# A change to a kernel

A Trainium2 kernel in raw Bass for eight cores. Each change is traced through the code before it is run; then its result is given, and at the end why.

## The inputs

From the reference program:

~~~python
D_MODEL = 1024
BATCH = 8
SEQ = 2048
DEPTH = 1
CTX_LEN = 256
GRID_W = 64
CHUNK = 64
EPS = 1e-6
RET_HEADS = 4
RET_DK = 256
RET_DV = 512
RET_QK = RET_HEADS * RET_DK
RET_V = RET_HEADS * RET_DV
ROPE_THETA = 10000.0
ROPE_FREQS = RET_DK // 4
SSD_INNER = 2 * D_MODEL
SSD_HEADDIM = 64
SSD_HEADS = SSD_INNER // SSD_HEADDIM
SSD_GROUPS = 8
SSD_HPG = SSD_HEADS // SSD_GROUPS
SSD_STATE = 128
SSD_BC = SSD_GROUPS * SSD_STATE
SSD_CONV_W = 5
SSD_CONV_DIM = SSD_INNER + 2 * SSD_BC
SSD_NORM_GROUP = SSD_INNER // SSD_GROUPS
N_BRANCH = 2
IN_SIZES = (RET_QK, RET_QK, RET_V, RET_V, SSD_INNER, SSD_CONV_DIM, 2 * SSD_HEADS, N_BRANCH * D_MODEL)
IN_OFFSETS = tuple(int(o) for o in np.cumsum(IN_SIZES)[:-1])
IN_DIM = int(sum(IN_SIZES))
def setup_inputs(seed: int = 0) -> dict:
    key = jax.random.key(seed)
    ks = jax.random.split(key, 20)
    nrm = lambda k, shape, scale: jax.random.normal(k, shape, jnp.float32) * scale
    x = nrm(ks[0], (BATCH, SEQ, D_MODEL), 1.0)
    c = nrm(ks[1], (BATCH, D_MODEL), 1.0)
    ctx = nrm(ks[2], (BATCH, CTX_LEN, D_MODEL), 1.0)
    c_ctx = nrm(ks[3], (D_MODEL,), 1.0)
    w_mod = nrm(ks[4], (DEPTH, D_MODEL, 3 * D_MODEL), 0.5 * D_MODEL ** -0.5)
    b_mod = nrm(ks[5], (DEPTH, 3 * D_MODEL), 0.02)
    norm_pre_w = 1.0 + nrm(ks[6], (DEPTH, D_MODEL), 0.02)
    norm_post_w = 1.0 + nrm(ks[7], (DEPTH, D_MODEL), 0.02)
    w_in = nrm(ks[8], (DEPTH, D_MODEL, IN_DIM), D_MODEL ** -0.5)
    gamma0 = 1.0 - 2.0 ** (-5.0 - np.arange(RET_HEADS))
    ret_decay = (jnp.asarray(np.log(gamma0 / (1.0 - gamma0)), jnp.float32)[None, None, :]
                 + nrm(ks[9], (DEPTH, 2, RET_HEADS), 0.1))
    ret_gn_w = 1.0 + nrm(ks[10], (DEPTH, RET_V), 0.02)
    ssd_conv_w = nrm(ks[11], (DEPTH, SSD_CONV_W, SSD_CONV_DIM), SSD_CONV_W ** -0.5)
    ssd_conv_b = nrm(ks[12], (DEPTH, SSD_CONV_DIM), 0.02)
    dt0 = jnp.exp(jax.random.uniform(ks[13], (DEPTH, 2, SSD_HEADS), jnp.float32,
                                     float(np.log(1e-3)), float(np.log(1e-1))))
    ssd_dt_bias = dt0 + jnp.log(-jnp.expm1(-dt0))
    ssd_a_log = jnp.log(jax.random.uniform(ks[14], (DEPTH, 2, SSD_HEADS), jnp.float32, 1.0, 16.0))
    ssd_D = 1.0 + nrm(ks[15], (DEPTH, SSD_HEADS), 0.1)
    ssd_norm_w = 1.0 + nrm(ks[16], (DEPTH, SSD_INNER), 0.02)
    w_ret_o = nrm(ks[17], (DEPTH, RET_V, D_MODEL), RET_V ** -0.5)
    w_ssd_o = nrm(ks[18], (DEPTH, SSD_INNER, D_MODEL), SSD_INNER ** -0.5)
    w_out = nrm(ks[19], (DEPTH, D_MODEL, D_MODEL), D_MODEL ** -0.5)
    return {'x': x, 'c': c, 'ctx': ctx, 'c_ctx': c_ctx, 'w_mod': w_mod, 'b_mod': b_mod,
            'norm_pre_w': norm_pre_w, 'norm_post_w': norm_post_w, 'w_in': w_in,
            'ret_decay': ret_decay, 'ret_gn_w': ret_gn_w, 'ssd_conv_w': ssd_conv_w,
            'ssd_conv_b': ssd_conv_b, 'ssd_dt_bias': ssd_dt_bias, 'ssd_a_log': ssd_a_log,
            'ssd_D': ssd_D, 'ssd_norm_w': ssd_norm_w, 'w_ret_o': w_ret_o, 'w_ssd_o': w_ssd_o,
            'w_out': w_out}
~~~

## The kernel

This version passes the check below. Parts that the changes do not touch are left out, as marked.

~~~python
import numpy as np
import ml_dtypes
from contextlib import ExitStack
import concourse.bass as bass
import concourse.mybir as mybir
from concourse.bass_utils import run_bass_kernel_spmd
F32 = mybir.dt.float32
BF16 = mybir.dt.bfloat16
AF = mybir.ActivationFunctionType
ALU = mybir.AluOpType
EPS = 1e-6
NTOK = 2304
# ... lines 13 to 18 left out
class Counts:
# ... lines 20 to 33 left out
    def step(self, name, *key):
        s, b = self.base(name)
        self.n[b] += 1
        self.seen[(name,) + key] = (name, self.n[b])
        return s, 1
# ... lines 39 to 43 left out
    def at(self, name, *key):
        return self.sem(name), self.table.get((name,) + key, (name, 1))[1]
    def slot(self, name, slot, *key):
        s, b = self.base(name + str(slot))
        self.n[b] += 16
        self.seen[(name,) + key] = (name + str(slot), self.n[b])
        return s, 16
# ... lines 51 to 53 left out
def emit_program(table):
# ... lines 55 to 82 left out
    w_in_v = w_in_d.rearrange("(kc p) n -> p kc n", p=128)
# ... lines 84 to 86 left out
    with ExitStack() as st:
        ct = Counts(nc, st, table)
        uid = [0]
        def sb(name, shape, dt, stack=st):
            uid[0] += 1
            return stack.enter_context(nc.sbuf_tensor("s%d_%s" % (uid[0], name), list(shape), dt))
        ps_all = st.enter_context(nc.psum_tensor("ps_all", [128, 4096], F32))
        def bank(i, n=1):
            return ps_all[:, i * 512:(i + n) * 512]
# ... lines 96 to 112 left out
        bwd_tiles = [1, 0] + list(range(17, 2, -1))
# ... lines 114 to 228 left out
        def stage_r(ph):
# ... lines 230 to 257 left out
            units = [("kc", 0)] + [("k", 0, b, t) for b in range(4) for t in range(2)] + [("v", 0, t) for t in range(18)]
# ... lines 259 to 290 left out
            def on_pe():
# ... lines 292 to 345 left out
                def back_state(h, s):
# ... lines 347 to 357 left out
                def fwd_state(h, c):
                    if c < 0:
                        pe.wait_ge(*ct.at("sbu", h, 6))
                    else:
                        pe.wait_ge(*ct.at("sfu", h, c - 1))
                    state(h, "sfm", c, c, [Kf[:, 2 * c + 2 + kt, :] for kt in range(2)], 2)
# ... lines 364 to 537 left out
            def on_dve():
# ... lines 539 to 565 left out
                def fwd_update(h, c):
                    dve.wait_ge(*ct.at("sfm", h, c))
                    if c < 0:
                        dve.wait_ge(*ct.at("Sb", h, 7))
                        dve.tensor_copy(out=S32[:], in_=bank(2, 2)).then_inc(*ct.step("sfu", h, c))
                    else:
                        dve.wait_ge(*ct.at("Sf", h, c))
                        dve.scalar_tensor_tensor(out=S32[:], in0=S32[:], scalar=g256[:, h:h + 1], in1=bank(2, 2), op0=ALU.mult, op1=ALU.add).then_inc(*ct.step("sfu", h, c))
# ... lines 574 to 641 left out
            def on_pool():
                def weights(h, u):
                    if h > 0:
                        pool.wait_ge(*ct.at("rproj", (("k", h - 1, 3, 1), ("q", h - 1, 3, 1), ("v", h - 1, 17), ("g", h - 1, 15))[u]))
                    c0 = (1024 + h * 256, h * 256, 2048 + h * 512, 4096 + h * 512)[u]
                    pool.dma_start(out=wR[u][:], in_=w_in_v[:, :, c0:c0 + (256 if u < 2 else 512)]).then_inc(*ct.slot("wr", u, h, u))
# ... lines 648 to 698 left out
        def stage_p(ph):
            wdt = sb("wdt", [128, 8, 64], BF16, ph)
            ssdc = sb("ssdc", [128, NC_SSD], F32, ph)
            identf = sb("identfP", [128, 128], F32, ph)
# ... lines 703 to 793 left out
            def on_dve():
# ... lines 795 to 802 left out
                dve.scalar_tensor_tensor(out=dt[:].rearrange(flat), in0=xd[:].rearrange(flat), scalar=0.0, in1=ee[:].rearrange(flat),
                                         op0=ALU.max, op1=ALU.add).then_inc(*ct.step("dts", 0))
                dve.wait_ge(*ct.at("dts", 0))
                dve.tensor_tensor(out=aa[:], in0=dt[:], in1=Aneg[:].unsqueeze(1).broadcast_to([128, 18, 64]), op=ALU.mult).then_inc(*ct.step("aa", 0))
                dve.tensor_scalar(out=lnd[:].rearrange(flat), in0=dt[:].rearrange(flat), scalar1=1e-37, scalar2=None, op0=ALU.max).then_inc(*ct.step("lnd", 0))
                for d in range(2):
                    dve.wait_ge(*ct.at("wrx", d, 1))
                    dve.tensor_tensor(out=wall[:, d, :, :], in0=wr[:, d, :, :], in1=dt[:, :, d * 32:(d + 1) * 32], op=ALU.mult)
# ... lines 811 to 813 left out
                for s in range(17):
                    dve.tensor_copy(out=ET[:, s, 1, :], in_=et[:, 1, bwd_tiles[s], :])
                for q in range(4):
                    dve.wait_ge(*ct.at("lnT", q))
                    dve.wait_ge(*ct.at("ATc", q))
                    dve.tensor_tensor(out=YT[:, q * 512:(q + 1) * 512], in0=bank(obank[q])[0:64, :], in1=AT[:, q * 512:(q + 1) * 512], op=ALU.subtract).then_inc(*ct.step("YTs", q))
                for s in (1, 2):
# ... lines 821 to 823 left out
                    dve.tensor_tensor(out=rA[:], in0=(AT if s == 1 else rA)[:], in1=spA[s - 1][:], op=ALU.subtract).then_inc(*ct.step("res", "A", s))
                    dve.wait_ge(*ct.at("spl", "Y", s - 1))
                    if s == 2:
                        dve.wait_ge(*ct.at("res", "Y", 1))
# ... lines 828 to 833 stand in the diff
            on_act()
            on_dve()
            on_pool()
        def stage_s(ph):
            XB = [sb("XB%d" % i, [128, 18, 384], BF16, ph) for i in range(2)]
            BT = [sb("BT%d" % i, [128, 2308], BF16, ph) for i in range(2)]
            CT = sb("CT", [128, 2308], BF16, ph)
            xsT = [sb("xsT%d" % i, [128, 2308], BF16, ph) for i in range(2)]
            raw = [sb("raw%d" % i, [128, 2312], F32, ph) for i in range(2)]
# ... lines 843 to 849 stand in the diff
            xwb = [sb("xwb%d" % i, [128, 256], BF16, ph) for i in range(4)]
            xwf = [sb("xwf%d" % i, [128, 256], BF16, ph) for i in range(2)]
            EL = sb("EL", [47, 2, 512], BF16, ph)
            ER = sb("ER", [47, 2, 4, 512], BF16, ph)
            gi = [sb("gi%d" % i, [128, 2, 256], BF16, ph) for i in range(2)]
            Dec = [sb("Dec%d" % i, [128, 2, 512], F32, ph) for i in range(2)]
            Ms = [sb("Ms%d" % i, [128, 2, 4, 128], BF16, ph) for i in range(2)]
            szT = sb("szT", [128, 2, NLAT], BF16, ph)
            e2 = [sb("e2_%d" % i, [128, 2, 256], F32, ph) for i in range(2)]
# ... lines 859 to 870 stand in the diff
            def chan(g, k):
                return (16 + g, g * 2, g * 2 + 1, 24 + g)[k]
            def slot_units(g, c):
# ... lines 874 to 878 left out
                    out = [("p", g, k, b) for b in ((0, 1), (2,), (3,), (4,))[j]]
                elif k == 3:
# ... lines 881 to 905 stand in the diff
            def ubank(u):
# ... lines 907 to 912 stand in the diff
                return bank(2 + (c // 2) % 2).rearrange("p (q t) -> p q t", q=2)[:, :, (c % 2) * 128:(c % 2) * 128 + 128]
            def on_sp():
                def quad(m):
# ... lines 916 to 918 left out
                    for d in range(2):
                        r0 = d * 32 + g * 4
                        sp.dma_start(out=ER[32 * d:32 * d + 3, m % 2, :, :], in_=XA_d[:, r0:r0 + 4, q * 512:(q + 1) * 512]).then_inc(*ct.slot("erow", m % 2, m, "x", d))
                        for s in range(3):
                            sp.dma_start(out=EL[32 * d + 3 + 4 * s:32 * d + 7 + 4 * s, m % 2, :], in_=YA_d[s, r0:r0 + 4, q * 512:(q + 1) * 512]).then_inc(*ct.slot("erow", m % 2, m, s, d))
                def y_store(g, p):
                    n = g * 8 + p
                    sp.wait_ge(*ct.at("fin", g, p))
                    sp.dma_start(out=ysT_d[g * 256:(g + 1) * 256, p * 256:(p + 1) * 256].rearrange("(fc p) t -> p fc t", p=128), in_=ysT[n % 2][:]).then_inc(*ct.slot("ysd", n % 2, n))
                sp.dma_start(out=negm[:].rearrange("p a b -> p (a b)"), in_=negm_d[:, :]).then_inc(*ct.dma("sconst", 0))
                sp.dma_start(out=identf[:], in_=identf_d[:, :]).then_inc(*ct.dma("sconst", 1))
# ... lines 930 to 934 left out
                for n in range(128):
# ... lines 936 to 945 stand in the diff
            def on_pe():
                def begin(u):
                    i = unit_no[u]
                    if i >= 2:
                        pe.wait_ge(*ct.at(*freed(units[i - 2])))
                    return ubank(u)
                def project(u):
                    ps = begin(u)
                    g, k, b = u[1:]
                    t0, w, r0 = nblocks(k)[b]
                    if b == 0:
                        pe.wait_ge(*ct.landed("ws", g, k))
                    for kc in range(8):
                        ins = pe.matmul(ps[:, 0:w], lhsT=wx[k % 2][:, kc, :], rhs=hT[:, kc, t0:t0 + w], start=(kc == 0), stop=(kc == 7))
                    ins.then_inc(*ct.step("sproj", u))
                def z_unit(u):
                    ps = begin(u)
                    g, blk, fc = u[1:]
                    if blk == 0 and fc == 0:
                        pe.wait_ge(*ct.landed("ws", g, 4))
                    for kc in range(8):
                        ins = pe.matmul(ps, lhsT=wz[:, kc, fc * 128:(fc + 1) * 128], rhs=hT[:, kc, 256 + blk * 512:768 + blk * 512], start=(kc == 0), stop=(kc == 7))
                    ins.then_inc(*ct.step("sproj", u))
                def exponents(g, c):
                    m = g * 4 + c // 4
# ... lines 971 to 978 stand in the diff
                        o = (c % 4) * 128
                        pe.matmul(bank(d).rearrange("p (r i) -> p r i", r=4), lhsT=EL[32 * d:32 * d + 15, m % 2, o:o + 128], rhs=ER[32 * d:32 * d + 15, m % 2, :, o:o + 128],
                                  start=False, stop=True).then_inc(*ct.step("E", g, c, d))
# ... lines 982 to 999 stand in the diff
                    u0 = ytok(2 + c)
                    pe.matmul(bank(5)[:, 0:256], lhsT=CT[:, u0:u0 + 128], rhs=Sf_st[c % 2][:], start=True, stop=True)
                    pe.matmul(bank(5)[:, 256:512], lhsT=CT[:, u0:u0 + 128], rhs=Sb_st[:, c, :], start=True, stop=True).then_inc(*ct.step("inter", g, c))
                def squares(g, p):
                    u = ("ssq", g, p)
                    ps = begin(u)
                    pe.wait_ge(*ct.at("sq", g, p))
                    for q in range(2):
                        ins = pe.matmul(ps[:, 0:256], lhsT=onesb[:], rhs=sqb[p % 2][:, q, :], start=(q == 0), stop=(q == 1))
                    ins.then_inc(*ct.step("ssq", g, p))
                def outputs(g, c):
                    yb = ybank(c)
                    p = c // 2
                    if c % 2 == 0:
                        if p >= 2:
                            pe.wait_ge(*ct.at("zm", g, p - 2))
                        elif g > 0:
                            pe.wait_ge(*ct.at("zm", g - 1, 6 + p))
                    if c == 0:
                        pe.wait_ge(*ct.at("dD", g))
                    pe.wait_ge(*ct.at("Ms", g, c))
                    pe.wait_ge(*ct.at("gi", g, c))
                    for q in range(2):
                        for d in range(2):
                            pe.matmul(yb[:, q, :], lhsT=gi[c % 2][:, d, q * 128:(q + 1) * 128], rhs=identb[:], start=(q == 0 and d == 0), stop=False, skip_group_check=True)
                    for r in range(4):
                        o = yb[64 * (r % 2):64 * (r % 2) + 64, r // 2, :]
                        x = XB[g % 2][:, 2 + c, r * 64:(r + 1) * 64]
                        pe.matmul(o, lhsT=x, rhs=dD[:, 0, r, :], start=False, stop=False, skip_group_check=True)
                        pe.matmul(o, lhsT=x, rhs=dD[:, 1, r, :], start=False, stop=False, skip_group_check=True)
                        pe.matmul(o, lhsT=x, rhs=Ms[c % 2][:, 0, r, :], start=False, stop=False, skip_group_check=True)
                        ins = pe.matmul(o, lhsT=x, rhs=Ms[c % 2][:, 1, r, :], start=False, stop=True, skip_group_check=True)
                    ins.then_inc(*ct.step("ymm", g, c))
                def transposes(u):
                    ps = begin(u).bitcast(BF16)
                    g, f, j = u[1:]
                    if j == 0:
                        pe.wait_ge(*ct.at("conv", g, f))
# ... lines 1038 to 1041 left out
                    ins.then_inc(*ct.step("xtr_s", u))
                def back_state(g, s):
# ... lines 1044 to 1052 stand in the diff
                    pe.wait_ge(*ct.at("xwf", g, t))
                    pe.matmul(ps[:, 0:256], lhsT=XB[g % 2][:, t, 256:384], rhs=xwf[t % 2][:], start=True, stop=True).then_inc(*ct.step("fmm", g, t))
                for b in range(5):
                    project(("p", 0, 0, b))
                for G in range(-1, 8):
                    for c in range(16):
                        if G >= 0:
                            if c < 14:
# ... lines 1061 to 1100 stand in the diff
                    if c >= 2:
                        act.wait_ge(*ct.at("Ms", g, c - 2))
                    elif g > 0:
                        act.wait_ge(*ct.at("Ms", g - 1, 14 + c))
                    for d in range(2):
                        act.wait_ge(*ct.at("E", g, c, d))
                        act.activation(out=Dec[c % 2][:, d, :], in_=bank(d), func=AF.Exp).then_inc(*ct.step("Dec", g, c, d))
                def raw_copy(u):
                    g, k, b = u[1:]
                    t0, w, r0 = nblocks(k)[b]
                    if b == 0:
                        if k >= 2:
                            act.wait_ge(*ct.at("tap", g, k - 2, 4))
                        elif g > 0:
                            act.wait_ge(*ct.at("tap", g - 1, k + 2, 4))
                        elif k < 2:
                            act.wait_ge(*ct.at("pad", 0))
                    act.wait_ge(*ct.at("sproj", u))
                    act.activation(out=raw[k % 2][:, r0:r0 + w], in_=ubank(u)[:, 0:w], func=AF.Copy).then_inc(*ct.step("raw", *u[1:]))
                def conv(g, k):
                    act.wait_ge(*ct.at("tap", g, k, 4))
                    bias = vecs[:, V_CONVB + chan(g, k):V_CONVB + chan(g, k) + 1]
                    if k == 3 and g > 0:
                        act.wait_ge(*ct.at("sc", g - 1, 15))
                        act.wait_ge(*ct.at("inter", g - 1, 15))
                    if k == 3:
                        act.activation(out=CT[:, 260:2308], in_=acc[:, 260:2308], func=AF.Silu, bias=bias).then_inc(*ct.step("conv", g, k))
                    else:
                        dst = (BT[g % 2], xsT[0], xsT[1])[k]
                        act.activation(out=dst[:], in_=acc[:], func=AF.Silu, bias=bias).then_inc(*ct.step("conv", g, k))
                def z_silu(u):
                    g, blk, fc = u[1:]
                    act.wait_ge(*ct.at("sproj", u))
                    if g > 0:
                        act.wait_ge(*ct.at("zm", g - 1, 2 * blk + 1))
                    act.activation(out=szT[:, fc, blk * 512:(blk + 1) * 512], in_=ubank(u), func=AF.Silu).then_inc(*ct.step("sz", *u[1:]))
                def square(g, p):
                    act.wait_ge(*ct.at("zm", g, p))
                    if p >= 2:
                        act.wait_ge(*ct.at("ssq", g, p - 2))
                    elif g > 0:
                        act.wait_ge(*ct.at("ssq", g - 1, 6 + p))
                    act.activation(out=sqb[p % 2][:], in_=e2[p % 2][:], func=AF.Square).then_inc(*ct.step("sq", g, p))
                def root(g, p):
                    act.wait_ge(*ct.at("ssq", g, p))
                    if p >= 2:
                        act.wait_ge(*ct.at("fin", g, p - 2))
                    elif g > 0:
                        act.wait_ge(*ct.at("fin", g - 1, 6 + p))
                    act.activation(out=rb[p % 2][:], in_=ubank(("ssq", g, p))[:, 0:256], func=AF.Ln, scale=1.0 / 256.0, bias=epsc[:, 0:1]).then_inc(*ct.step("rbl", g, p))
                    act.wait_ge(*ct.at("rbl", g, p))
                    act.activation(out=rb[p % 2][:], in_=rb[p % 2][:], func=AF.Exp, scale=-0.5).then_inc(*ct.step("rb", g, p))
                def xb_copy(u):
                    g, f, j = u[1:]
                    act.wait_ge(*ct.at("xtr_s", u))
                    act.activation(out=XB[g % 2][:, j * 6:j * 6 + 6, (256, 0, 128)[f]:(256, 0, 128)[f] + 128],
# ... lines 1157 to 1163 stand in the diff
                        act.wait_ge(*ct.at("inter", g, c - 2))
                    elif g > 0:
                        act.wait_ge(*ct.at("inter", g - 1, 14 + c))
                    act.activation(out=Sf_st[c % 2][:], in_=Sf32[(c + 1) % 2][:], func=AF.Copy).then_inc(*ct.step("Sfc", g, c))
# ... lines 1168 to 1170 left out
                for G in range(-1, 8):
                    for c in range(16):
# ... lines 1173 to 1213 stand in the diff
                    u = 0 if k < 3 else 260
                    if kk == 0:
                        dve.wait_ge(*ct.at("raw", g, k, len(nblocks(k)) - 1))
                        if k > 0:
                            dve.wait_ge(*ct.at("conv", g, k - 1))
                        elif g > 0:
                            dve.wait_ge(*ct.at("conv", g - 1, 3))
                        dve.tensor_scalar(out=acc[:, u:2308], in0=raw[k % 2][:, u:2308], scalar1=wk, scalar2=None, op0=ALU.mult).then_inc(*ct.step("tap", g, k, 0))
                    else:
                        dve.wait_ge(*ct.at("tap", g, k, kk - 1))
                        dve.scalar_tensor_tensor(out=acc[:, u:2308], in0=raw[k % 2][:, u + kk:2308 + kk], scalar=wk, in1=acc[:, u:2308],
                                                 op0=ALU.mult, op1=ALU.add).then_inc(*ct.step("tap", g, k, kk))
                def masked(g, c):
                    dve.wait_ge(*ct.at("sc", g, c))
                    dve.wait_ge(*ct.at("Dec", g, c, 1))
                    if c >= 2:
                        dve.wait_ge(*ct.at("ymm", g, c - 2))
                    elif g > 0:
                        dve.wait_ge(*ct.at("ymm", g - 1, 14 + c))
                    dve.tensor_tensor(out=Ms[c % 2][:].rearrange("p d r i -> p (d r) i"), in0=bank(4)[:, 0:128].unsqueeze(1).broadcast_to([128, 8, 128]),
                                      in1=Dec[c % 2][:].rearrange("p d (r i) -> p (d r) i", r=4), op=ALU.mult).then_inc(*ct.step("Ms", g, c))
                def scaled_inter(g, c):
# ... lines 1236 to 1240 left out
                    dve.tensor_tensor(out=gi[c % 2][:].rearrange("p d (r q) -> p d r q", q=64), in0=bank(5).rearrange("p (d r q) -> p d r q", d=2, r=4),
                                      in1=ecs[:, c, :, g * 4:(g + 1) * 4].unsqueeze(3).broadcast_to([128, 2, 4, 64]), op=ALU.mult).then_inc(*ct.step("gi", g, c))
                def gated(g, p):
                    dve.wait_ge(*ct.at("ymm", g, 2 * p + 1))
                    dve.wait_ge(*ct.at("sz", g, p // 2, 1))
                    if p >= 2:
                        dve.wait_ge(*ct.at("sq", g, p - 2))
                        dve.wait_ge(*ct.at("fin", g, p - 2))
                    elif g > 0:
                        dve.wait_ge(*ct.at("sq", g - 1, 6 + p))
                        dve.wait_ge(*ct.at("fin", g - 1, 6 + p))
                    dve.tensor_tensor(out=e2[p % 2][:], in0=bank(2 + p % 2).rearrange("p (q t) -> p q t", q=2), in1=szT[:, :, p * 256:(p + 1) * 256], op=ALU.mult).then_inc(*ct.step("zm", g, p))
                def finish(g, p):
                    n = g * 8 + p
                    dve.wait_ge(*ct.at("rb", g, p))
                    if n >= 2:
                        dve.wait_ge(*ct.landed("ysd", n - 2))
                    dve.tensor_tensor(out=ysT[n % 2][:], in0=e2[p % 2][:], in1=rb[p % 2][:].unsqueeze(1).broadcast_to([128, 2, 256]), op=ALU.mult).then_inc(*ct.step("fin", g, p))
                def heads(tile):
                    return tile[:].rearrange("p (r q) -> p r q", q=64)
                def decay(g, s, d):
                    return ET[:, s, d, g * 4:(g + 1) * 4].unsqueeze(2).broadcast_to([128, 4, 64])
                def back_update(g, s):
                    if s == 0:
# ... lines 1265 to 1279 stand in the diff
                        dve.wait_ge(*ct.at("fmm", g, 0))
                        if g > 0:
# ... lines 1282 to 1285 left out
                    dve.tensor_tensor(out=heads(Tf32), in0=heads(Sf32[(t - 1) % 2]), in1=decay(g, t, 0), op=ALU.mult).then_inc(*ct.step("fmul", g, t))
# ... lines 1287 to 1290 left out
                    dve.tensor_tensor(out=Sf32[t % 2][:], in0=Tf32[:], in1=ps, op=ALU.add).then_inc(*ct.step("fadd", g, t))
                for G in range(-1, 8):
                    for c in range(16):
                        k, j = c // 4, c % 4
                        if G < 7 and j == 3:
                            tap(G + 1, k, 4)
                        if G >= 0:
# ... lines 1298 to 1320 stand in the diff
            def on_pool():
# ... lines 1322 to 1328 stand in the diff
                    elif g > 0 and k < 2:
                        pool.wait_ge(*ct.at("sproj", ("p", g - 1, k + 2, len(nblocks(k + 2)) - 1)))
                    c0 = 8192 + chan(g, k) * 128 if k < 4 else 6144 + g * 256
                    pool.dma_start(out=(wx[k % 2] if k < 4 else wz)[:], in_=w_in_v[:, :, c0:c0 + (128 if k < 4 else 256)]).then_inc(*ct.slot("ws", k % 2 if k < 4 else 2, g, k))
                def skip_weights(g):
                    if g > 0:
# ... lines 1335 to 1350 stand in the diff
                def back_x(g, s):
                    if s >= 4:
                        pool.wait_ge(*ct.at("bmm", g, s - 4))
                    if s == 0:
                        pool.wait_ge(*ct.at("xbev", g, 2, 2))
                    weighted(g, xwb[s % 4], bwd_tiles[s], 1).then_inc(*ct.step("xwb", g, s))
                def fwd_x(g, t):
# ... lines 1358 to 1365 stand in the diff
                for rv in raw:
                    for (p0, p1) in ((0, 2), (258, 262), (2310, 2312)):
                        ins = pool.memset(rv[:, p0:p1], 0.0)
# ... lines 1369 to 1390 stand in the diff
            on_dve()
            on_pool()
        def stage_o(ph):
# ... lines 1394 to 1408 left out
            def on_sp():
                def y_load(br, tb):
                    if br == 1:
                        sp.wait_ge(*ct.at("oo", unit(3, tb, 1)))
                    sp.dma_start(out=yB[:, tb, :, :], in_=(yrT_d if br == 0 else ysT_d)[:, tb * 512:(tb + 1) * 512].rearrange("(kc p) t -> p kc t", p=128)).then_inc(*ct.slot("yb", tb, br, tb))
# ... lines 1414 to 1475 left out
            def on_act():
                def weights(n, q):
                    i = n * 8 + q
                    act.wait_ge(*ct.landed("wst", i))
                    if q == 0 and n >= 2:
                        act.wait_ge(*ct.at("oo", unit(n - 2, 3, 1)))
                    fac = V_GNW if n < 4 else V_SNW
                    for j in range(2):
                        kc = q * 2 + j
                        ins = act.activation(out=wo[n % 2][:, kc, :], in_=wst[i % 2][:, j, :], func=AF.Identity,
                                             scale=vecs[:, fac + kc:fac + kc + 1])
                    ins.then_inc(*ct.step("wcast", i))
# ... lines 1488 to 1539 left out
            def on_pool():
# ... lines 1541 to 1547 left out
                for n in range(8):
                    if n >= 4:
                        for tb in range(4):
                            for f in range(2):
# ... lines 1552 to 1554 left out
                                pool.tensor_tensor(out=mdst, in0=mdst, in1=tm[u % 2][:], op=ALU.add).then_inc(*ct.step("madd", u))
                    if n + 2 < 8:
                        gate_weights(n + 2)
                    if n == 1:
                        pool.dma_start(out=wf[:], in_=w_out_d.rearrange("(kc p) n -> p kc n", p=128)).then_inc(*ct.slot("wfl", 0, 0))
                for t in range(16):
                    pool.wait_ge(*ct.landed("xf", t // 4 * 4 + 3))
                    pool.wait_ge(*ct.at("scl", t))
                    pool.tensor_tensor(out=oF[t % 4][:], in0=oF[t % 4][:], in1=xF[t], op=ALU.add).then_inc(*ct.step("res", t))
# ... lines 1564 to 1568 left out
        for label, stage in enumerate((stage_h, stage_r, stage_p, stage_s, stage_o)):
            with ExitStack() as ph:
                stage(ph)
            if stage is stage_r:
                early.close()
# ... lines 1574 to 1579 stand in the diff
            join(label)
        return nc, ct.seen
# ... lines 1582 to 1584 left out
def host_constants():
# ... lines 1586 to 1611 left out
    return dict(identb=identb, erc=erc, ropet=ropet, dlt=dlt, io=io, ko=ko, ssdc=ssdc, negm=negm,
                identf=np.eye(128, dtype=np.float32))
# ... lines 1614 to 1649 left out
~~~

## The check

Each version is built for the chip and then run in the instruction-level simulator with its race detector on. The run must end, and the outputs must be finite and agree with the reference within bounds. A version can fail by a data race, a semaphore race, a deadlock, NaN or inf, wrong values, a read of memory that it has not written, or a refusal by the build. The simulator fills memory that was never written with NaN and refuses most reads of bytes that still belong to an earlier tile.

## Change 1, to the kernel above

~~~diff
--- before.py
+++ after.py
@@ -828,6 +828,9 @@
                     dve.tensor_tensor(out=rY[:], in0=(YT if s == 1 else rY)[:], in1=spY[s - 1][:], op=ALU.subtract).then_inc(*ct.step("res", "Y", s))
             def on_pool():
                 pool.dma_start(out=wdt[:], in_=w_in_v[:, :, 12288:12352]).then_inc(*ct.slot("wdt", 0, 0))
+                pool.dma_start(out=wx[0][:], in_=w_in_v[:, :, 8192 + 16 * 128:8192 + 17 * 128]).then_inc(*ct.slot("ws", 0, 0, 0))
+                pool.dma_start(out=wx[1][:], in_=w_in_v[:, :, 8192:8320]).then_inc(*ct.slot("ws", 1, 0, 1))
+                pool.dma_start(out=wz[:], in_=w_in_v[:, :, 6144:6400]).then_inc(*ct.slot("ws", 2, 0, 4))
                 pool.wait_ge(*ct.at("xyst", "Y", 2))
             on_sp()
             on_pe()
@@ -843,7 +846,7 @@
             acc = sb("acc", [128, 2308], F32, ph)
             Sb_st = sb("Sb_st", [128, 16, 256], BF16, ph)
             Sf_st = [sb("Sf_st%d" % i, [128, 256], BF16, ph) for i in range(2)]
-            Sb32 = [sb("Sb32_%d" % i, [128, 256], F32, ph) for i in range(2)]
+            Sb32 = [sb("Sb32_%d" % i, [128, 256], F32, ph) for i in range(4)]
             Sf32 = [sb("Sf32_%d" % i, [128, 256], F32, ph) for i in range(2)]
             Tb32 = sb("Tb32", [128, 256], F32, ph)
             Tf32 = sb("Tf32", [128, 256], F32, ph)
@@ -859,12 +862,11 @@
             sqb = [sb("sqb%d" % i, [128, 2, 256], BF16, ph) for i in range(2)]
             rb = [sb("rb%d" % i, [128, 256], F32, ph) for i in range(2)]
             ysT = [sb("ysT%d" % i, [128, 2, 256], BF16, ph) for i in range(2)]
-            wz = sb("wzS", [128, 8, 256], BF16, ph)
-            wx = [sb("wxS%d" % i, [128, 8, 128], BF16, ph) for i in range(2)]
             negm = sb("negm", [128, 2, 512], BF16, ph)
             identf = sb("identf", [128, 128], F32, ph)
             onesb = sb("onesb", [128, 128], BF16, ph)
             dD = sb("dD", [128, 2, 4, 128], BF16, ph)
+            dDt = sb("dDt", [128, 4, 128], F32, ph)
             epsc = sb("epsc", [128, 1], F32, ph)
             def nblocks(k):
                 return ([] if k == 3 else [(0, 256, 2)]) + [(256 + q * 512, 512, 262 + q * 512) for q in range(4)]
@@ -881,25 +883,25 @@
                     out = [("p", g, k, j)]
                 if c >= 4 and c % 4 < 3:
                     out.append(("t", g, c // 4 - 1, c % 4))
-                if c in (7, 11, 15):
-                    out += [("z", g, (c - 7) // 4, 0), ("z", g, (c - 7) // 4, 1)]
+                if c % 4 == 3:
+                    out += [("z", g, c // 4, 0), ("z", g, c // 4, 1)]
                 return out
             units = [("p", 0, 0, b) for b in range(5)]
             for G in range(-1, 8):
                 for c in range(16):
-                    if G >= 0 and c < 14:
-                        units.append(("fs", G, c + 3))
-                    if G >= 0 and c >= 2 and c % 2 == 0:
-                        units.append(("ssq", G, c // 2 - 1))
+                    if G >= 0 and c < 13:
+                        units.append(("fs", G, c + 4))
+                    if G >= 0 and c >= 3 and c % 2 == 1:
+                        units.append(("ssq", G, (c - 3) // 2))
                     units += slot_units(G + 1, c)
-                if G < 7:
-                    units += [("z", G + 1, 3, 0), ("z", G + 1, 3, 1)]
-                if G >= 0:
+                if G == 7:
                     units.append(("ssq", G, 7))
-                if G < 7:
+                else:
                     for s in range(17):
-                        if s in (2, 4, 6):
+                        if s in (2, 4, 6, 8):
                             units.append(("fs", G + 1, s // 2 - 1))
+                        if s == 6 and G >= 0:
+                            units.append(("ssq", G, 7))
                         if s in (6, 8, 10, 12, 14) and G < 6:
                             units.append(("p", G + 2, 0, (s - 6) // 2))
             unit_no = {u: i for i, u in enumerate(units)}
@@ -907,6 +909,8 @@
                 return bank(6 + unit_no[u] % 2)
             def freed(u):
                 return ({"p": "raw", "z": "sz", "ssq": "rbl", "t": "xbev", "fs": "fadd"}[u[0]],) + u[1:]
+            def bbank(s):
+                return bank(5 - s % 2)
             def ytok(u0):
                 return u0 * 128 if u0 < 2 else 260 + (u0 - 2) * 128
             def ybank(c):
@@ -936,10 +940,11 @@
                     g, c = n // 16, n % 16
                     if c % 4 == 3 and n // 4 + 2 < 32:
                         quad(n // 4 + 2)
-                    if c >= 2 and c % 2 == 0:
-                        y_store(g, c // 2 - 1)
-                    if c == 0 and g > 0:
-                        y_store(g - 1, 7)
+                    if c >= 4 and c % 2 == 0:
+                        y_store(g, c // 2 - 2)
+                    if c < 2 and g > 0:
+                        y_store(g - 1, 6 + c)
+                y_store(7, 6)
                 y_store(7, 7)
                 for n in (62, 63):
                     sp.wait_ge(*ct.landed("ysd", n))
@@ -971,8 +976,8 @@
                     for d in range(2):
                         if c > 0:
                             pe.wait_ge(*ct.at("Dec", g, c - 1, d))
-                        else:
-                            pe.wait_ge(*ct.at("badd", g, 16 - d))
+                        elif g > 0:
+                            pe.wait_ge(*ct.at("Dec", g - 1, 15, d))
                         if c % 4 == 0 and d == 0:
                             pe.wait_ge(*ct.landed("erow", m, 2, 1))
                         pe.matmul(bank(d), lhsT=identb[:], rhs=negm[:, d, :], start=True, stop=False)
@@ -982,18 +987,16 @@
                 def scores(g, c):
                     if c >= 1:
                         pe.wait_ge(*ct.at("Ms", g, c - 1))
-                    elif g > 0:
-                        pe.wait_ge(*ct.at("Ms", g - 1, 15))
-                    if c == 0:
+                    else:
+                        pe.wait_ge(*ct.at("badd", g, 15))
                         pe.wait_ge(*ct.at("conv", g, 3))
                     u0 = ytok(2 + c)
                     pe.matmul(bank(4)[:, 0:128], lhsT=BT[g % 2][:, u0:u0 + 128], rhs=CT[:, u0:u0 + 128], start=True, stop=True).then_inc(*ct.step("sc", g, c))
                 def inter(g, c):
                     if c >= 1:
                         pe.wait_ge(*ct.at("gi", g, c - 1))
-                    elif g > 0:
-                        pe.wait_ge(*ct.at("gi", g - 1, 15))
-                    if c == 0:
+                    else:
+                        pe.wait_ge(*ct.at("badd", g, 16))
                         pe.wait_ge(*ct.at("conv", g, 3))
                         pe.wait_ge(*ct.at("Scopy", g, 16))
                     pe.wait_ge(*ct.at("Sfc", g, c))
@@ -1044,9 +1047,9 @@
                     if s >= 2:
                         pe.wait_ge(*ct.at("badd", g, s - 2))
                     elif g > 0:
-                        pe.wait_ge(*ct.at("Dec", g - 1, 15, s))
+                        pe.wait_ge(*ct.at("gi" if s == 0 else "Ms", g - 1, 15))
                     pe.wait_ge(*ct.at("xwb", g, s))
-                    pe.matmul(bank(s % 2)[:, 0:256], lhsT=XB[g % 2][:, bwd_tiles[s], 256:384], rhs=xwb[s % 4][:], start=True, stop=True).then_inc(*ct.step("bmm", g, s))
+                    pe.matmul(bbank(s)[:, 0:256], lhsT=XB[g % 2][:, bwd_tiles[s], 256:384], rhs=xwb[s % 4][:], start=True, stop=True).then_inc(*ct.step("bmm", g, s))
                 def fwd_state(g, t):
                     u = ("fs", g, t)
                     ps = begin(u)
@@ -1061,40 +1064,41 @@
                                 exponents(G, c + 2)
                             if c < 15:
                                 inter(G, c + 1)
-                            if c < 14:
-                                fwd_state(G, c + 3)
-                            if c >= 2 and c % 2 == 0:
-                                squares(G, c // 2 - 1)
                             outputs(G, c)
-                        for u in slot_units(G + 1, c):
+                            if c < 13:
+                                fwd_state(G, c + 4)
+                            if c >= 3 and c % 2 == 1:
+                                squares(G, (c - 3) // 2)
+                        new = slot_units(G + 1, c)
+                        for u in new:
                             if u[0] == "p":
                                 project(u)
                             elif u[0] == "t":
                                 transposes(u)
-                            else:
-                                z_unit(u)
                         if G >= 0 and c < 14:
                             scores(G, c + 2)
-                    if G < 7:
-                        z_unit(("z", G + 1, 3, 0))
-                        z_unit(("z", G + 1, 3, 1))
-                    if G >= 0:
-                        squares(G, 7)
+                        for u in new:
+                            if u[0] == "z":
+                                z_unit(u)
                     if G == 7:
+                        squares(7, 7)
                         break
                     g = G + 1
-                    for s in range(17):
-                        back_state(g, s)
-                        if s in (2, 4, 6):
-                            fwd_state(g, s // 2 - 1)
-                        if s in (6, 8, 10, 12, 14) and g < 7:
-                            project(("p", g + 1, 0, (s - 6) // 2))
                     if g == 0:
                         pe.wait_ge(*ct.at("sconst", 2))
                     exponents(g, 0)
+                    for s in range(17):
+                        back_state(g, s)
+                        if s in (2, 4, 6, 8):
+                            fwd_state(g, s // 2 - 1)
+                        if s == 6 and G >= 0:
+                            squares(G, 7)
+                        if s in (6, 8, 10, 12, 14) and g < 7:
+                            project(("p", g + 1, 0, (s - 6) // 2))
+                        if s == 10:
+                            exponents(g, 1)
                     scores(g, 0)
                     inter(g, 0)
-                    exponents(g, 1)
                     scores(g, 1)
             def on_act():
                 def decays(g, c):
@@ -1157,7 +1161,7 @@
                                    in_=ubank(u).bitcast(BF16)[:, 0:768].rearrange("p (a b) -> p a b", b=128), func=AF.Copy).then_inc(*ct.step("xbev", *u[1:]))
                 def back_copy(g, s):
                     act.wait_ge(*ct.at("badd", g, s))
-                    act.activation(out=Sb_st[:, 16 - s, :], in_=Sb32[s % 2][:], func=AF.Copy).then_inc(*ct.step("Scopy", g, s))
+                    act.activation(out=Sb_st[:, 16 - s, :], in_=Sb32[s % 4][:], func=AF.Copy).then_inc(*ct.step("Scopy", g, s))
                 def fwd_copy(g, c):
                     act.wait_ge(*ct.at("fadd", g, c + 1))
                     if c >= 2:
@@ -1173,41 +1177,39 @@
                         if G >= 0:
                             if c < 14:
                                 decays(G, c + 2)
+                            if c >= 3 and c % 2 == 1:
+                                root(G, (c - 3) // 2)
+                            if c < 14:
+                                fwd_copy(G, c + 2)
                             if c >= 2 and c % 2 == 0:
-                                root(G, c // 2 - 1)
-                        new = slot_units(G + 1, c)
-                        for u in new:
+                                square(G, c // 2 - 1)
+                        if c % 4 == 3 and G < 7:
+                            conv(G + 1, c // 4)
+                        for u in slot_units(G + 1, c):
                             if u[0] == "p":
                                 raw_copy(u)
                             elif u[0] == "t":
                                 xb_copy(u)
-                        if G >= 0 and c < 14:
-                            fwd_copy(G, c + 2)
-                        if G >= 0 and c % 2 == 1:
-                            square(G, c // 2)
-                        if c in (3, 7, 11) and G < 7:
-                            conv(G + 1, c // 4)
-                        for u in new:
-                            if u[0] == "z" and c < 15:
+                            else:
                                 z_silu(u)
+                    if G >= 0:
+                        square(G, 7)
                     if G == 7:
                         root(7, 7)
                         break
                     g = G + 1
-                    conv(g, 3)
-                    for blk in (2, 3):
-                        for fc in range(2):
-                            z_silu(("z", g, blk, fc))
-                    if G >= 0:
-                        root(G, 7)
                     for s in range(1, 17):
                         back_copy(g, s)
+                        if s == 4:
+                            decays(g, 0)
                         if s in (5, 7):
                             fwd_copy(g, (s - 5) // 2)
                         if s in (6, 8, 10, 12, 14) and g < 7:
                             raw_copy(("p", g + 1, 0, (s - 6) // 2))
-                    decays(g, 0)
-                    decays(g, 1)
+                        if s == 7 and G >= 0:
+                            root(G, 7)
+                        if s == 11:
+                            decays(g, 1)
             def on_dve():
                 def tap(g, k, kk):
                     wk = vecs[:, V_CONVW + kk * 32 + chan(g, k):V_CONVW + kk * 32 + chan(g, k) + 1]
@@ -1265,15 +1267,15 @@
                         dve.wait_ge(*ct.at("bmm", g, 0))
                         if g > 0:
                             dve.wait_ge(*ct.at("Scopy", g - 1, 16))
-                        dve.tensor_copy(out=Sb32[0][:], in_=bank(0)[:, 0:256]).then_inc(*ct.step("badd", g, 0))
+                        dve.tensor_copy(out=Sb32[0][:], in_=bbank(0)[:, 0:256]).then_inc(*ct.step("badd", g, 0))
                         return
                     dve.wait_ge(*ct.at("badd", g, s - 1))
-                    dve.tensor_tensor(out=heads(Tb32), in0=heads(Sb32[(s - 1) % 2]), in1=decay(g, s, 1), op=ALU.mult).then_inc(*ct.step("bmul", g, s))
-                    if s >= 3:
-                        dve.wait_ge(*ct.at("Scopy", g, s - 2))
+                    dve.tensor_tensor(out=heads(Tb32), in0=heads(Sb32[(s - 1) % 4]), in1=decay(g, s, 1), op=ALU.mult).then_inc(*ct.step("bmul", g, s))
+                    if s >= 5:
+                        dve.wait_ge(*ct.at("Scopy", g, s - 4))
                     dve.wait_ge(*ct.at("bmul", g, s))
                     dve.wait_ge(*ct.at("bmm", g, s))
-                    dve.tensor_tensor(out=Sb32[s % 2][:], in0=Tb32[:], in1=bank(s % 2)[:, 0:256], op=ALU.add).then_inc(*ct.step("badd", g, s))
+                    dve.tensor_tensor(out=Sb32[s % 4][:], in0=Tb32[:], in1=bbank(s)[:, 0:256], op=ALU.add).then_inc(*ct.step("badd", g, s))
                 def fwd_update(g, t):
                     ps = ubank(("fs", g, t))[:, 0:256]
                     if t == 0:
@@ -1298,23 +1300,27 @@
                             if c < 15:
                                 masked(G, c + 1)
                                 scaled_inter(G, c + 1)
-                            if c < 14:
-                                fwd_update(G, c + 3)
-                            if c >= 2 and c % 2 == 0:
-                                finish(G, c // 2 - 1)
+                            if c >= 4 and c % 2 == 0:
+                                finish(G, c // 2 - 2)
                             if c % 2 == 1:
                                 gated(G, c // 2)
                         if G < 7 and j < 3:
                             if j == 0:
                                 tap(G + 1, k, 0)
                             tap(G + 1, k, j + 1)
-                    if G >= 0:
-                        finish(G, 7)
+                        if G >= 0 and c < 13:
+                            fwd_update(G, c + 4)
                     if G == 7:
+                        finish(7, 6)
+                        finish(7, 7)
                         break
                     for s in range(17):
                         back_update(G + 1, s)
-                        if s in (2, 4, 6):
+                        if s == 1 and G >= 0:
+                            finish(G, 6)
+                        if s == 10 and G >= 0:
+                            finish(G, 7)
+                        if s in (2, 4, 6, 8):
                             fwd_update(G + 1, s // 2 - 1)
                     masked(G + 1, 0)
                     scaled_inter(G + 1, 0)
@@ -1322,7 +1328,7 @@
                 def weights(g, k):
                     if g > 7:
                         return
-                    if k == 4 and g > 0:
+                    if k == 4:
                         pool.wait_ge(*ct.at("sproj", ("z", g - 1, 3, 1)))
                     elif k in (2, 3):
                         pool.wait_ge(*ct.at("sproj", ("p", g, k - 2, len(nblocks(k - 2)) - 1)))
@@ -1335,16 +1341,12 @@
                         pool.wait_ge(*ct.at("ymm", g - 1, 15))
                     else:
                         pool.wait_ge(*ct.at("sconst", 2))
-                    if g > 0:
-                        pool.wait_ge(*ct.at("fin", g - 1, 6))
-                        pool.wait_ge(*ct.at("sq", g - 1, 6))
-                    dDt = e2[0][:].rearrange("p d (r i) -> p (d r) i", i=128)
-                    pool.tensor_tensor(out=dDt, in0=identf[:].unsqueeze(1).broadcast_to([128, 4, 128]),
+                    pool.tensor_tensor(out=dDt[:], in0=identf[:].unsqueeze(1).broadcast_to([128, 4, 128]),
                                        in1=rowss[:, R_D - RS + g * 4:R_D - RS + g * 4 + 4].unsqueeze(2).broadcast_to([128, 4, 128]), op=ALU.mult).then_inc(*ct.step("dDx", g, 0))
                     pool.wait_ge(*ct.at("dDx", g, 0))
-                    pool.tensor_copy(out=dD[:, 0, :, :], in_=dDt).then_inc(*ct.step("dDx", g, 1))
+                    pool.tensor_copy(out=dD[:, 0, :, :], in_=dDt[:]).then_inc(*ct.step("dDx", g, 1))
                     pool.wait_ge(*ct.at("dDx", g, 1))
-                    pool.tensor_tensor(out=dD[:, 1, :, :], in0=dDt, in1=dD[:, 0, :, :], op=ALU.subtract).then_inc(*ct.step("dD", g))
+                    pool.tensor_tensor(out=dD[:, 1, :, :], in0=dDt[:], in1=dD[:, 0, :, :], op=ALU.subtract).then_inc(*ct.step("dD", g))
                 def weighted(g, out, t, d):
                     return pool.tensor_tensor(out=out[:].rearrange("p (r q) -> p r q", q=64), in0=XB[g % 2][:, t, 0:256].rearrange("p (r q) -> p r q", q=64),
                                               in1=wall[:, d, t, g * 4:(g + 1) * 4].unsqueeze(2).broadcast_to([128, 4, 64]), op=ALU.mult)
@@ -1358,8 +1360,6 @@
                     if t >= 2:
                         pool.wait_ge(*ct.at("fmm", g, t - 2))
                     weighted(g, xwf[t % 2], t, 0).then_inc(*ct.step("xwf", g, t))
-                for k in (0, 1, 4):
-                    weights(0, k)
                 pool.memset(EL[:], 1.0).then_inc(*ct.step("el1", 0))
                 pool.memset(onesb[:], 1.0)
                 pool.memset(epsc[:], EPS).then_inc(*ct.step("epsc", 0))
@@ -1369,22 +1369,22 @@
                 ins.then_inc(*ct.step("pad", 0))
                 for G in range(-1, 8):
                     for c in range(16):
-                        if G >= 0 and c < 14:
-                            fwd_x(G, c + 3)
+                        if G >= 0 and c < 13:
+                            fwd_x(G, c + 4)
                         if c in (0, 4) and G < 7:
                             weights(G + 1, 2 + c // 4)
                         if c in (8, 12):
                             weights(G + 2, c // 4 - 2)
-                        if c == 2 and G >= 0:
-                            weights(G + 1, 4)
                     if G == 7:
                         break
                     for s in range(17):
                         back_x(G + 1, s)
-                        if s in (2, 4, 6):
+                        if s in (2, 4, 6, 8):
                             fwd_x(G + 1, s // 2 - 1)
                         if s == 3:
                             skip_weights(G + 1)
+                        if s == 12:
+                            weights(G + 2, 4)
             on_sp()
             on_pe()
             on_act()
@@ -1574,6 +1574,8 @@
                 mid = ExitStack()
                 ET = sb("ET", [128, 17, 2, 32], F32, mid)
                 wall = sb("wall", [128, 2, 18, 32], F32, mid)
+                wz = sb("wzS", [128, 8, 256], BF16, mid)
+                wx = [sb("wxS%d" % i, [128, 8, 128], BF16, mid) for i in range(2)]
                 ecs = sb("ecs", [128, 16, 2, 32], F32, mid)
             if stage is stage_s:
                 mid.close()
~~~

### Trace

1. Hunks in order.
- Stage P, Pool: three DMAs into `wx[0]`, `wx[1]`, `wz`, on slots ws0, ws1, ws2.
- `Sb32`: 2 buffers become 4. `wz`, `wx` leave the stage S stack. `dDt` is added.
- `slot_units` and `units`: z pairs at c=3,7,11,15; fs one chunk earlier; ssq at odd c; ssq 7 at s=6.
- `bbank(s)`: back state moves from banks 0/1 to 5/4.
- SP: y_store is later.
- PE: waits of `exponents`, `scores`, `inter`, `back_state`; issue order; exponents 0 and 1 moved.
- ACT, DVE: order of root, square, conv, decays, finish, fwd_update; `Sb32` index mod 4.
- Pool: `weights` for k=4; `dDt` replaces e2; early weights removed; fwd_x is earlier.
- Driver: `wz`, `wx` are allocated in `mid`.

2. Who writes `wx`, `wz` before the first read? Old `weights(0,0)` used c0 = 8192+16*128, `weights(0,1)` 8192, `weights(0,4)` 6144; the new DMAs use the same columns, shapes and slot keys. `mid` opens after stage R and before `join(label)`, and closes only after stage S. The first `project(("p",0,0,0))` still has `pe.wait_ge(*ct.landed("ws", g, k))`, and z_unit waits for k=4. Reuse: `weights(0,2)` waits for sproj p(0,0,4), `weights(0,3)` for p(0,1,4), and the first k=4 call is now g=1, waiting for z(0,3,1). No increment on these slots overlaps an unfinished wait through these calls. How `base` and `join` treat a count crossing stages is left out, so no fault can be claimed there.

3. Does the unit order match the PE order? At G=0, c=3 the list gives fs 7, ssq 0, p(1,1,4), z(1,0,0), z(1,0,1). PE issues `fwd_state(0,7)`, `squares(0,0)`, the projection, scores, then both z units. Scores is not a unit. At s=6 the list gives fs 2, ssq(G,7), p 0, and PE the same. Forward states run t=0..3 at s=2,4,6,8, then 4..16 for c=0..12: 17 in all. At G=7 the tail is ssq 5, ssq 6, ssq 7. The bank parity agrees everywhere.

4. Can `begin` deadlock?
- At c=3, p waits for fadd(0,7), at the end of DVE's c=3. DVE first needs sc 4 and Dec 4 (from c=2), inter 4 and ymm 3, all issued earlier by PE. z fc=0 waits for rbl 0: ACT's root needs ssq 0, issued before p. z fc=1 waits for p's raw copy; ACT reaches it after conv(1,0), which needs tap 4 at the start of DVE's c=3.
- z_silu waits for zm(0,1); gated(0,1) is DVE's c=3, after ymm 3. It closes.
- At s=8, fs 3 waits for rbl(G,7). ACT's root at s=7 needs badd 7 and fadd 2, which need PE work up to s=7 and fs 2. ssq 7 itself waits for fadd 1, from s=4. No cycle.
- c=15: conv(G+1,3) waits for tap 4, sc(G,15) and inter(G,15); PE issued those at c=13 and c=14.

5. Banks 4 and 5. Back state s=0 writes bank 5 after gi(g-1,15), s=1 bank 4 after Ms(g-1,15); those are the last DVE readers. Later s waits for badd(s-2). s=15 is bank 4 and s=16 bank 5; `scores` at c=0 waits for badd 15 and `inter` for badd 16. DVE may then read bank 5 while PE writes bank 4, which are different banks. The Trainium skill's PSUM page makes two engines in one bank the collision, so these waits are needed and present.

6. Banks 0 and 1 are now free of back states. `exponents(g,0)` waits for Dec(g-1,15,d), the last ACT read. `exponents(g,1)` at s=10 waits for Dec(g,0,d), produced at ACT's s=4, which needs only badd 4 and E 0. decays(g,1) at s=11 waits for Ms(g-1,15) before overwriting `Dec[1]`. For g=0, `sconst` 2 and erow precede the use. Quad 4g is issued by SP at c=11 of the previous group.

7. Rotation of `Sb32`. s=4 overwrites buffer 0, last read by bmul 1; badd 1 to badd 3 are waited for in between. s=5 overwrites buffer 1 and waits for Scopy 1. s=16 overwrites buffer 0 and waits for Scopy 12. Next group, s=0 waits for Scopy 16, whose count covers buffers 1 to 3 too, as ACT is FIFO. Back copies read `Sb32[s % 4]`. `Sb_st` is not overwritten early: conv(g,3) on ACT has already waited for inter(g-1,15).

8. Forward state. Sfc 0 and 1 run at ACT's s=5 and 7 after fadd 1 and 2. At c=0, ACT copies chunk 2 after fadd 3 (s=8), while DVE's fwd_update(4) would overwrite `Sf32[0]`, read by Sfc(1). DVE lines 1287-1290 are left out, so that guard is not printed. Sfc(1) stands at ACT's s=7, and neither it nor anything ahead of it on ACT waits for work that needs fwd_update(4), so a data wait on it cannot deadlock. The middle case, fadd 8 at c=4 against Sfc 5 at ACT's c=3, is alike. fadd 16 against Sfc 13 comes at c=12 and 11. The update function itself is not altered.

9. Norm chain. gated p is at c=2p+1, square p at 2p+2, squares and root p at 2p+3, finish p at 2p+4, before gated p+2 at 2p+5. finish 6 is at s=1 (rb 6 is from ACT's c=15), finish 7 at s=10 (rb 7 from s=7). y_store covers p=0..5 at c=4..14, 6 and 7 at the next group's c=0 and 1; the last two close the run. finish(7,6) waits for y 4, stored at c=12. `rb`, `sqb`, `e2` and `ysT` keep their reuse waits.

10. `szT`: block 3 now goes in the loop at c=15; `z_silu` waits for zm(g-1,7). Does CT survive? conv 3's waits on sc and inter, 15 each, close it.

11. `dDt`: dropping the e2 waits is right once the tile is its own. Its previous reader, step dD(g-1), precedes ymm(g-1,15), since outputs waited for dD; Pool waits for that ymm. Writer to reader goes through dDx 0 and 1. Pool touches only SBUF.

12. Pool pacing. fwd_x(3) at s=8 waits on fmm 1 or earlier work. weights(g+1,4) at s=12 waits for z(g,3,1), already issued at c=15. weights k=3 at c=4 waits for p(g,1,4), issued at c=3. Each closes.

13. Space. Stage S gains 2048 bytes for `Sb32` and 2048 for `dDt`; `wz` and `wx` only change stack there. Stage P gains 4096+2*2048 = 8192 bytes. The tiles in the left-out lines prevent a total. This stays an open but unsupported risk.

14. Weighing: no printed line gives a race or cycle. The riskiest new access is the back state in banks 4 and 5 between two groups, closed by the gi/Ms waits on entry and badd 15/16 on exit. Residual risks are the unseen SBUF total and the semaphore treatment across the join. The forecast is that the version passes.

Verdict before the run: it passes the check (chance of passing: 82 in 100).

### Result

The version passed the check.

## Why change 1 passed

A near version deadlocked:

~~~text
DeadlockException: Deadlock detected!
simulate(): machine quiescent with 5 timeline(s) still parked — deadlock:
  Core 0: PE waits for ACT, ACT waits for PE.
  Core 0: PE is stuck at I-9341 (EventSemaphore, just before kernel.py:1057): s_rbl (Sem222) is 7 and must be >= 8. ACT I-16454 (Activation, kernel.py:1154) would add 1, but comes 4 instructions after I-16450, where ACT is stuck; 56 more instructions would add to it.
  Core 0: ACT is stuck at I-16450 (EventSemaphore, just before kernel.py:1123): s_sproj (Sem200) is 55 and must be >= 56. PE I-9352 (Matmult, kernel.py:964) would add 1, but comes 11 instructions after I-9341, where PE is stuck; 160 more instructions would add to it.
[cut]
~~~

From that version to this one:

~~~diff
--- before.py
+++ after.py
@@ -1207,5 +1207,5 @@
                         if s in (6, 8, 10, 12, 14) and g < 7:
                             raw_copy(("p", g + 1, 0, (s - 6) // 2))
-                        if s == 8 and G >= 0:
+                        if s == 7 and G >= 0:
                             root(G, 7)
                         if s == 11:
~~~

The place where the near version failed is the PSUM rotation `bank(6 + unit_no[u] % 2)`, where `begin` waits for `freed(units[i - 2])`. In the back pass the units run fs 2, ssq 7 and p 0 at s=6, then fs 3 and p 1 at s=8. So `fwd_state(g, 3)` waits for `rbl` of `("ssq", G, 7)`, and PE issues `project(("p", g + 1, 0, 1))` only after it. On ACT, `root(G, 7)` must therefore stand before the `raw_copy` of s=8. `if s == 7 and G >= 0:` puts it there. What it and the ACT work ahead of it wait for (among them ssq 7 and p 0 from s=6, badd up to 7, fadd up to 2) does not depend on fs 3.

The near version had `if s == 8 and G >= 0:` below the `raw_copy`. Its message fits G=0: `s_rbl` is 7 and must be 8, the eighth root. `s_sproj` is 55 and must be 56; with 19 p and 8 z units per group, 54 are done after two groups, 55 is p(2,0,0) and 56 is p(2,0,1). ACT waited for that projection, and PE waited for the root behind it. The rule comes from the code and the message: on in-order queues, the release of a bank must not stand behind a wait for the bank's next user, or for work that the producing engine issues after that user.

The trace in hindsight. The forecast was right. Step 4 decided it: it took fs 3's wait on rbl(G,7) and showed that ACT's root at s=7 needs only earlier PE work. It left out the raw copy of p 0 at s=6 from the root's predecessors; PE issues that projection before s=8, so the conclusion holds. One detail is false: step 6 says that `Dec(g,0,d)` at ACT's s=4 needs only badd 4 and E 0, but for g > 0 `decays(g, 0)` also waits for `Ms` of (g-1, 14). DVE issues that at c=13 of the previous group, so the conclusion of step 6 holds. Step 8 rested on left-out guards of `Sf32`, step 13 on an SBUF total that cannot be formed, and step 2 on how counts cross the join. The pass settles that the build found the space and that the checker found no fault in the other two; it settles nothing about the chip.

To carry over. When units that share rotating PSUM banks are reordered across two in-order engines, find for each unit the one that used its bank before (with the two banks here, the unit two places earlier) and check that its release on the evacuating engine stands before any wait for the bank's next user or for work that the producing engine issues after that user.
